# Layer 1's second value projection of the memory moves from the start of its mixer to the end of layer 0's expert phase, with changes to the slot ring and to the engine of the weight split

A Trainium2 kernel in Tile, reviewed for correctness before it was run.

## The reference

~~~python
import jax
import jax.numpy as jnp
from jax import lax
import numpy as np
D_MODEL = 1024
BATCH = 1
SEQ = 256
DEPTH = 2
CHUNK = 64
MEM_LEN = 256
RET_HEADS = 4
RET_HD = 128
RET_W = RET_HEADS * RET_HD
ROPE_BASE = 10000.0
RWKV_HEADS = 8
RWKV_HD = 64
RWKV_W = RWKV_HEADS * RWKV_HD
W_LORA = 64
A_LORA = 64
G_LORA = 128
RWKV_GN_EPS = 64e-5
XA_HEADS = 4
XA_HD = D_MODEL // XA_HEADS
N_EXPERTS = 16
N_GROUPS = 4
EXPERTS_PER_GROUP = N_EXPERTS // N_GROUPS
TOP_K = 2
D_EXPERT = 512
ALPHA = (2 * DEPTH) ** 0.25
BETA = (8 * DEPTH) ** -0.25
LN_EPS = 1e-5
RET_COLS = 4 * RET_W
RWKV_COLS = 3 * RWKV_W + W_LORA + A_LORA + G_LORA
GATE_COLS = 2 * D_MODEL
N_IN = RET_COLS + RWKV_COLS + GATE_COLS
kernel_name = 'hybrid_retention_rwkv7_memxattn_groupmoe_deepnorm'
def layer_norm(x, g, b, eps=LN_EPS):
    xf = x.astype(jnp.float32)
    mu = jnp.mean(xf, axis=-1, keepdims=True)
    var = jnp.mean(jnp.square(xf - mu), axis=-1, keepdims=True)
    y = (xf - mu) * lax.rsqrt(var + eps)
    return (y * g.astype(jnp.float32) + b.astype(jnp.float32)).astype(x.dtype)
def group_norm(y, eps):
    yf = y.astype(jnp.float32)
    mu = jnp.mean(yf, axis=-1, keepdims=True)
    var = jnp.mean(jnp.square(yf - mu), axis=-1, keepdims=True)
    yn = (yf - mu) * lax.rsqrt(var + eps)
    return yn.reshape(*y.shape[:-2], -1).astype(y.dtype)
def rotary(t, pos):
    half = t.shape[-1] // 2
    inv_freq = ROPE_BASE ** (-jnp.arange(half, dtype=jnp.float32) / half)
    ang = pos.astype(jnp.float32)[:, None] * inv_freq[None, :]
    cos = jnp.cos(ang)[None, :, None, :].astype(t.dtype)
    sin = jnp.sin(ang)[None, :, None, :].astype(t.dtype)
    t1, t2 = t[..., :half], t[..., half:]
    return jnp.concatenate([t1 * cos - t2 * sin, t1 * sin + t2 * cos], axis=-1)
def retention(q, k, v):
    B, S, H, hd = q.shape
    N = S // CHUNK
    dt = q.dtype
    log_gamma = jnp.log(1.0 - 2.0 ** (-5.0 - jnp.arange(H, dtype=jnp.float32)))
    c = jnp.arange(CHUNK, dtype=jnp.float32)
    inner_mask = jnp.exp(log_gamma[:, None, None] * jnp.abs(c[:, None] - c[None, :])).astype(dt)
    k_decay = jnp.exp(log_gamma[:, None] * (CHUNK - 1 - c)).astype(dt)
    q_decay = jnp.exp(log_gamma[:, None] * (c + 1.0)).astype(dt)
    n = jnp.arange(N, dtype=jnp.float32)
    dn = n[:, None] - 1.0 - n[None, :]
    chunk_decay = jnp.where(dn >= 0, jnp.exp(log_gamma[:, None, None] * CHUNK * jnp.maximum(dn, 0.0)), 0.0).astype(dt)
    to_chunks = lambda t: t.reshape(B, N, CHUNK, H, hd).transpose(0, 3, 1, 2, 4)
    qc, kc, vc = to_chunks(q), to_chunks(k * hd ** -0.5), to_chunks(v)
    scores = jnp.einsum('bhncd,bhnmd->bhncm', qc, kc) * inner_mask[:, None]
    inner = jnp.einsum('bhncm,bhnme->bhnce', scores, vc)
    kv = jnp.einsum('bhncd,bhnce->bhnde', kc * k_decay[:, None, :, None], vc)
    state_in = jnp.einsum('hni,bhide->bhnde', chunk_decay, kv)
    cross = jnp.einsum('bhncd,bhnde->bhnce', qc * q_decay[:, None, :, None], state_in)
    y = inner + cross
    return y.transpose(0, 2, 3, 1, 4).reshape(B, S, H, hd)
def token_shift(p, mu):
    prev = jnp.pad(p[:, :-1], ((0, 0), (1, 0), (0, 0)))
    return p + mu * (prev - p)
def rwkv7_time_mix(p, w_up, w0, a_up, a0, g_up, k_k, k_a, r_k, ln_g, ln_b):
    B, S, _ = p.shape
    dt = p.dtype
    r, k, v, dw, da, dg = jnp.split(
        p, [RWKV_W, 2 * RWKV_W, 3 * RWKV_W, 3 * RWKV_W + W_LORA, 3 * RWKV_W + W_LORA + A_LORA], axis=-1)
    w_log = -jax.nn.softplus(-(w0 + jnp.tanh(dw) @ w_up)) - 0.5
    decay = jnp.exp(-jnp.exp(w_log.astype(jnp.float32))).astype(dt)
    a = jax.nn.sigmoid(a0 + da @ a_up)
    g = jax.nn.sigmoid(dg) @ g_up
    heads = lambda t: t.reshape(B, S, RWKV_HEADS, RWKV_HD)
    kk = heads(k * k_k).astype(jnp.float32)
    kk = (kk / jnp.maximum(jnp.linalg.norm(kk, axis=-1, keepdims=True), 1e-12)).astype(dt)
    k = k * (1.0 + (a - 1.0) * k_a)
    r_h, k_h, v_h, a_h, w_h = heads(r), heads(k), heads(v), heads(a), heads(decay)
    def step(state, inp):
        r_t, w_t, k_t, v_t, kk_t, a_t = inp
        sa = jnp.einsum('bhvk,bhk->bhv', state, -kk_t)
        state = (state * w_t[:, :, None, :]
                 + sa[..., None] * (kk_t * a_t)[:, :, None, :]
                 + v_t[..., None] * k_t[:, :, None, :])
        return state, jnp.einsum('bhvk,bhk->bhv', state, r_t)
    time_major = lambda t: jnp.swapaxes(t, 0, 1).astype(dt)
    s0 = jnp.zeros((B, RWKV_HEADS, RWKV_HD, RWKV_HD), dt)
    _, y = lax.scan(step, s0, (time_major(r_h), time_major(w_h), time_major(k_h),
                               time_major(v_h), time_major(kk), time_major(a_h)))
    y = jnp.swapaxes(y, 0, 1)
    y = group_norm(y, RWKV_GN_EPS) * ln_g + ln_b
    bonus = jnp.sum(r_h * k_h * r_k, axis=-1, keepdims=True) * v_h
    return (y + bonus.reshape(B, S, RWKV_W)) * g
def hybrid_mixer(x, w_in, ret_gn_g, rwkv_mu, rwkv_w_up, rwkv_w0, rwkv_a_up, rwkv_a0, rwkv_g_up,
                 rwkv_k_k, rwkv_k_a, rwkv_r_k, rwkv_ln_g, rwkv_ln_b, w_ret_up, w_rwkv_up, w_out):
    B, S, _ = x.shape
    p = x @ w_in
    p_ret = p[..., :RET_COLS]
    p_rwkv = p[..., RET_COLS:RET_COLS + RWKV_COLS]
    p_gate = p[..., RET_COLS + RWKV_COLS:]
    q, k, v, g = jnp.split(p_ret, 4, axis=-1)
    heads = lambda t: t.reshape(B, S, RET_HEADS, RET_HD)
    pos = jnp.arange(S)
    y_ret = retention(rotary(heads(q), pos), rotary(heads(k), pos), heads(v))
    y_ret = jax.nn.silu(g) * (group_norm(y_ret, LN_EPS) * ret_gn_g)
    y_rwkv = rwkv7_time_mix(token_shift(p_rwkv, rwkv_mu), rwkv_w_up, rwkv_w0, rwkv_a_up, rwkv_a0,
                            rwkv_g_up, rwkv_k_k, rwkv_k_a, rwkv_r_k, rwkv_ln_g, rwkv_ln_b)
    gate_ret, gate_rwkv = jnp.split(jax.nn.sigmoid(p_gate), 2, axis=-1)
    merged = gate_ret * (y_ret @ w_ret_up) + gate_rwkv * (y_rwkv @ w_rwkv_up)
    return merged @ w_out
def memory_cross_attention(x, mem, wq, wkv, wo):
    B, S, _ = x.shape
    M = mem.shape[1]
    q = (x @ wq).reshape(B, S, XA_HEADS, XA_HD)
    k, v = jnp.split(mem @ wkv, 2, axis=-1)
    k = k.reshape(B, M, XA_HEADS, XA_HD)
    v = v.reshape(B, M, XA_HEADS, XA_HD)
    s = jnp.einsum('bshd,bmhd->bhsm', q, k).astype(jnp.float32) * XA_HD ** -0.5
    probs = jax.nn.softmax(s, axis=-1).astype(x.dtype)
    o = jnp.einsum('bhsm,bmhd->bshd', probs, v).reshape(B, S, D_MODEL)
    return o @ wo
def grouped_moe(x, router_w, router_bias, w_gate, w_up, w_down):
    B, S, D = x.shape
    t = x.reshape(-1, D)
    affinity = jax.nn.sigmoid((t @ router_w).astype(jnp.float32))
    choice = affinity + router_bias.astype(jnp.float32)
    group_score = jnp.sum(lax.top_k(choice.reshape(-1, N_GROUPS, EXPERTS_PER_GROUP), TOP_K)[0], axis=-1)
    best_group = jnp.argmax(group_score, axis=-1)
    in_group = (jnp.arange(N_EXPERTS) // EXPERTS_PER_GROUP)[None, :] == best_group[:, None]
    _, idx = lax.top_k(jnp.where(in_group, choice, -jnp.inf), TOP_K)
    wts = jnp.take_along_axis(affinity, idx, axis=-1)
    wts = wts / jnp.sum(wts, axis=-1, keepdims=True)
    combine = jnp.sum(jax.nn.one_hot(idx, N_EXPERTS, dtype=jnp.float32) * wts[..., None], axis=1).astype(x.dtype)
    y = jnp.zeros_like(t)
    for e in range(N_EXPERTS):
        h = jax.nn.silu(t @ w_gate[e]) * (t @ w_up[e])
        y = y + combine[:, e:e + 1] * (h @ w_down[e])
    return y.reshape(B, S, D)
def setup_inputs(seed: int = 0) -> dict:
    key = jax.random.key(seed)
    ks = iter(jax.random.split(key, 48))
    nrm = lambda shape, scale: scale * jax.random.normal(next(ks), shape, jnp.float32)
    L = DEPTH
    return {
        'x': nrm((BATCH, SEQ, D_MODEL), 1.0),
        'mem': nrm((BATCH, MEM_LEN, D_MODEL), 1.0),
        'ln_in_g': 1.0 + nrm((D_MODEL,), 0.02),
        'ln_in_b': nrm((D_MODEL,), 0.02),
        'router_w': nrm((D_MODEL, N_EXPERTS), D_MODEL ** -0.5),
        'router_bias': nrm((N_EXPERTS,), 0.01),
        'w_in': nrm((L, D_MODEL, N_IN), D_MODEL ** -0.5),
        'ret_gn_g': 1.0 + nrm((L, RET_W), 0.02),
        'rwkv_mu': jax.random.uniform(next(ks), (L, RWKV_COLS), jnp.float32),
        'rwkv_w_up': nrm((L, W_LORA, RWKV_W), 0.5 * W_LORA ** -0.5),
        'rwkv_w0': jnp.linspace(-6.0, -1.0, RWKV_W, dtype=jnp.float32)[None, :] + nrm((L, RWKV_W), 0.1),
        'rwkv_a_up': nrm((L, A_LORA, RWKV_W), 0.5 * A_LORA ** -0.5),
        'rwkv_a0': nrm((L, RWKV_W), 0.1),
        'rwkv_g_up': nrm((L, G_LORA, RWKV_W), G_LORA ** -0.5),
        'rwkv_k_k': 0.85 + nrm((L, RWKV_W), 0.05),
        'rwkv_k_a': 1.0 + nrm((L, RWKV_W), 0.05),
        'rwkv_r_k': nrm((L, RWKV_HEADS, RWKV_HD), 0.1),
        'rwkv_ln_g': 1.0 + nrm((L, RWKV_W), 0.02),
        'rwkv_ln_b': nrm((L, RWKV_W), 0.02),
        'w_ret_up': nrm((L, RET_W, D_MODEL), RET_W ** -0.5),
        'w_rwkv_up': nrm((L, RWKV_W, D_MODEL), RWKV_W ** -0.5),
        'w_out': nrm((L, D_MODEL, D_MODEL), BETA * D_MODEL ** -0.5),
        'ln1_g': 1.0 + nrm((L, D_MODEL), 0.02),
        'ln1_b': nrm((L, D_MODEL), 0.02),
        'xa_wq': nrm((L, D_MODEL, D_MODEL), D_MODEL ** -0.5),
        'xa_wkv': nrm((L, D_MODEL, 2 * D_MODEL), D_MODEL ** -0.5),
        'xa_wo': nrm((L, D_MODEL, D_MODEL), BETA * D_MODEL ** -0.5),
        'ln2_g': 1.0 + nrm((L, D_MODEL), 0.02),
        'ln2_b': nrm((L, D_MODEL), 0.02),
        'moe_w_gate': nrm((L, N_EXPERTS, D_MODEL, D_EXPERT), D_MODEL ** -0.5),
        'moe_w_up': nrm((L, N_EXPERTS, D_MODEL, D_EXPERT), D_MODEL ** -0.5),
        'moe_w_down': nrm((L, N_EXPERTS, D_EXPERT, D_MODEL), BETA * D_EXPERT ** -0.5),
        'ln3_g': 1.0 + nrm((L, D_MODEL), 0.02),
        'ln3_b': nrm((L, D_MODEL), 0.02),
    }
def reference(x, mem, ln_in_g, ln_in_b, router_w, router_bias, w_in, ret_gn_g, rwkv_mu, rwkv_w_up,
              rwkv_w0, rwkv_a_up, rwkv_a0, rwkv_g_up, rwkv_k_k, rwkv_k_a, rwkv_r_k, rwkv_ln_g, rwkv_ln_b,
              w_ret_up, w_rwkv_up, w_out, ln1_g, ln1_b, xa_wq, xa_wkv, xa_wo, ln2_g, ln2_b,
              moe_w_gate, moe_w_up, moe_w_down, ln3_g, ln3_b):
    x = layer_norm(x, ln_in_g, ln_in_b)
    for l in range(DEPTH):
        h = hybrid_mixer(x, w_in[l], ret_gn_g[l], rwkv_mu[l], rwkv_w_up[l], rwkv_w0[l], rwkv_a_up[l],
                         rwkv_a0[l], rwkv_g_up[l], rwkv_k_k[l], rwkv_k_a[l], rwkv_r_k[l], rwkv_ln_g[l],
                         rwkv_ln_b[l], w_ret_up[l], w_rwkv_up[l], w_out[l])
        x = layer_norm(ALPHA * x + h, ln1_g[l], ln1_b[l])
        h = memory_cross_attention(x, mem, xa_wq[l], xa_wkv[l], xa_wo[l])
        x = layer_norm(ALPHA * x + h, ln2_g[l], ln2_b[l])
        h = grouped_moe(x, router_w, router_bias, moe_w_gate[l], moe_w_up[l], moe_w_down[l])
        x = layer_norm(ALPHA * x + h, ln3_g[l], ln3_b[l])
    return x
_drawn_inputs = setup_inputs
def setup_inputs(seed=0):
    import zlib
    import numpy as np
    out = dict(_drawn_inputs(seed))
    spreads = {}
    factors = {'ret_gn_g': 3.206,
     'rwkv_w_up': 3.009,
     'rwkv_a0': 3.744,
     'rwkv_k_k': 8.0,
     'rwkv_ln_g': 6.409,
     'rwkv_ln_b': 3.221}
    for name, (base, spread) in spreads.items():
        noise = np.random.default_rng([zlib.crc32(name.encode()), seed]).standard_normal(out[name].shape)
        drawn = base * np.exp(spread * noise) if base else spread * noise
        out[name] = jnp.asarray(drawn.astype(out[name].dtype))
    for name, factor in factors.items():
        out[name] = (out[name] * factor).astype(out[name].dtype)
    return out
~~~

## The kernel before

This version passed the check below.

Parts that the change does not touch are left out, as marked.

~~~python
import math
from contextlib import ExitStack
from itertools import chain
import numpy as np
import concourse.bass as bass
import concourse.tile as tile
from concourse import mybir
F32 = mybir.dt.float32
F32R = mybir.dt.float32r
BF16 = mybir.dt.bfloat16
I32 = mybir.dt.int32
AF = mybir.ActivationFunctionType
OP = mybir.AluOpType
AX = mybir.AxisListType
PSUM = bass.MemoryType.PSUM
L = 2
S = 256
D = 1024
DK = D // 128
CH = 64
NE = 16
NP = NE // 2
FE = 512
CAP = 64
RET_W = 512
RW_W = 512
RET_COLS = 4 * RET_W
RW_COLS = 3 * RW_W + 256
GATE0 = RET_COLS + RW_COLS
NMORE = 5
NEXTRA = 4
NQ = 0
NM = 1
W2 = 8
NXE = 6
PREP = 6
REST = 3
PREPF = 3
OUTF = 0
FILL = ((3,) * 2 + (2,) * 6 + (2,) * 4 + (0,) * 14,
        (1,) * 2 + (3,) * 6 + (1,) * 4 + (0,) * 14)
ALPHA = float((2 * L) ** 0.25)
LN_EPS = 1e-5
GN_EPS = 64e-5
WSCALE = math.exp(-0.5)
V_MU, V_W0, V_A0, V_KK, V_KA, V_RK, V_LG, V_LB, V_GN = 0, 14, 18, 22, 26, 30, 34, 38, 42
NVEC = 46
def _constants():
# ... lines 49 to 88 left out
    always = ["ident", "tri", "i64", "id16", "id64", "desc", "tie"]
    return pack(always), pack([k for k in c if k not in always])
(CONST, COFF), (MIXC, MOFF) = _constants()
def flat(ap):
    n = len(ap.shape) - 1
    names = " ".join("abcdefg"[:n])
    return ap.rearrange(f"p {names} -> p ({names})") if n > 1 else ap
def DQ(nc):
    return nc.sync
class Build:
    def __init__(self, tc, a, taps=None, layers=L, stop=None):
        self.tc, self.nc, self.a, self.taps, self.layers, self.stop = tc, tc.nc, a, taps or {}, layers, stop
        self.ahead = []
    def tap(self, name, ap):
        if name in self.taps:
            self.nc.sync.dma_start(out=self.taps[name], in_=ap)
    def mm(self, out, lhsT, rhs, start, stop):
        self.nc.tensor.matmul(out, lhsT, rhs, start=start, stop=stop, skip_group_check=True)
    def tr(self, out, in_):
        k = in_.shape[0]
        self.nc.tensor.transpose(out, in_, self.c["ident"][:k, :k])
    def split(self, src, hi, lo, eng=None):
        self.nc.scalar.copy(out=hi, in_=src)
        (eng or self.nc.vector).tensor_sub(out=lo, in0=src, in1=hi)
    def behind(self, ins):
        return self.tc.issue_after(ins.ins)
    def slot(self, shape):
        pool, name, bufs = self.ring[0]
        self.ring = self.ring[1:] + self.ring[:1]
        return pool.tile(shape, F32, name=name, tag=name, bufs=bufs)
    def fetch(self, src, shape):
        raw = self.slot(shape)
        self.nc.sync.dma_start(out=raw, in_=src)
        return raw
    def prefetch(self, pieces):
        for src, shape in pieces:
            self.ahead.append((src, self.fetch(src, shape)))
    def take(self, src, shape):
        if self.ahead:
            want, raw = self.ahead.pop(0)
            assert str(want) == str(src)
        else:
            raw = self.fetch(src, shape)
        return raw
    def weights(self, src, shape):
        raw = self.take(src, shape)
        n = shape[1] // 2
        for j in range(2):
            w = self.wpool.tile([128, 2, n, shape[2]], F32R, name="wh", tag="wh", bufs=self.nhi)
            hi, lo = w[:, 0], w[:, 1]
            self.split(flat(raw[:, j * n:j * n + n, :]), flat(hi), flat(lo))
            yield hi, lo
    def cols(self, w, c0, n=256):
        return self.weights(*self.piece(w, 0, w.shape[0] // 128, c0, n))
    def rows(self, w, k0, nk, c0, n):
        return self.weights(*self.piece(w, k0, nk, c0, n))
    @staticmethod
    def piece(w, k0, nk, c0, n):
        return w.rearrange("(k p) c -> p k c", p=128)[:, k0:k0 + nk, c0:c0 + n], [128, nk, n]
    @staticmethod
    def finish(steps):
        while True:
            try:
# ... lines 152 to 164 left out
    def dense_col(self, ps, w, x, nk):
        xh, xl = x
        n = nk // 2
        for q, (hi, lo) in enumerate(w):
            for i in range(n):
                k = q * n + i
                for cb in range(2):
                    s = slice(cb * 128, cb * 128 + 128)
                    first, last = k == 0 and cb == 0, k == nk - 1
                    self.mm(ps[:, cb, :], hi[:, i, s], xh[:, k, :], first, False)
                    self.mm(ps[:, cb, :], hi[:, i, s], xl[:, k, :], False, False)
                    self.mm(ps[:, cb, :], lo[:, i, s], xh[:, k, :], False, last)
                if i % (n // 2) == n // 2 - 1:
                    yield
    def dense_nat(self, ps, w, x, k0, nk, first, last):
        xh, xl = x
        n = nk // 2
        for q, (hi, lo) in enumerate(w):
            for tb in range(2):
                t = slice(tb * 128, tb * 128 + 128)
                for i in range(n):
                    j = q * n + i
                    f, l = first and j == 0, last and j == nk - 1
                    self.mm(ps[tb], xh[:, k0 + j, t], hi[:, i, :], f, False)
                    self.mm(ps[tb], xh[:, k0 + j, t], lo[:, i, :], False, False)
                    self.mm(ps[tb], xl[:, k0 + j, t], hi[:, i, :], False, l)
                yield
    def transposed(self, x, xT=None):
        xT = xT or [self.xt.tile([128, DK, 256], F32R, name=f"xT{i}") for i in range(2)]
        for k in range(0, DK, 2):
            ps = self.tp([128, 2, 2, 128])
            for j in range(2):
                for tb in range(2):
                    self.tr(ps[:, j, tb, :], x[:, tb, (k + j) * 128:(k + j + 1) * 128])
            self.split(flat(ps), flat(xT[0][:, k:k + 2, :]), flat(xT[1][:, k:k + 2, :]))
        return xT
    def root(self, v, shape):
        nc = self.nc
        n = math.prod(shape[1:])
        i = self.small.tile([128, n], I32, name="rti")
        y = self.small.tile([128, n], F32, name="rty")
        e = self.small.tile([128, n], F32, name="rte")
# ... lines 207 to 220 left out
    def layer_norm(self, src, gb, out, eps=LN_EPS):
        nc = self.nc
        st = [self.small.tile([128, 2, 6], F32, name="lnst") for _ in range(2)]
        mv, v, n, e, y = (self.small.tile([128, 2, i], F32, name=f"ln{k}") for k, i in zip("mvney", (2, 1, 1, 1, 1)))
        i = self.small.tile([128, 2], I32, name="lni")
# ... lines 226 to 246 left out
    def run(self):
        tc, nc, a = self.tc, self.nc, self.a
        with ExitStack() as ctx:
            const = ctx.enter_context(tc.tile_pool(name="const", bufs=1))
            self.wpool = ctx.enter_context(tc.tile_pool(name="weights", bufs=1))
            self.small = ctx.enter_context(tc.tile_pool(name="small", bufs=2))
            self.xp = ctx.enter_context(tc.tile_pool(name="x", bufs=1))
            self.xt = ctx.enter_context(tc.tile_pool(name="xt", bufs=1))
            self.aux = ctx.enter_context(tc.tile_pool(name="aux", bufs=1))
            self.pp = ctx.enter_context(tc.tile_pool(name="psum", bufs=1, space=PSUM))
            self.dram = ctx.enter_context(tc.tile_pool(name="spill", bufs=1, space=bass.MemoryType.DRAM))
            self.spilled = {}
            self.blkin = self.dram.tile([64, 1040], F32, name="blkin")
            self.blkout = self.dram.tile([64, 1040], F32, name="blkout")
            self.nraw, self.nhi, self.nq = 3, 3, 8
            self.ring = [(self.wpool, "raw", self.nraw)] * self.nraw
            cst = const.tile(list(CONST.shape), F32, name="cst")
            nc.sync.dma_start(out=cst[:, 0:128], in_=a["const"][:, 0:128])
            self.ones = const.tile([128, 128], F32, name="ones")
            nc.vector.memset(self.ones, 1.0)
            self.c = {k: cst[:, i:j] for k, (i, j) in COFF.items()}
            self.rw = const.tile([128, DK, 2, NE], F32R, name="rw")
            self.rbias = const.tile([128, NE], F32, name="rbias")
            self.identr = const.tile([128, 128], F32R, name="identr")
            self.cst = cst
            x = None
            for l in range(self.layers):
                x = self.moe(l, *self.mixer_cross(l, x))
            for j in range(2):
# ... lines 276 to 278 left out
    def first(self, fp):
        nc, a = self.nc, self.a
        self.dense_tag = self.turn_tag = "b", 4
        warm = fp.tile([128, 512], BF16, name="warm")
        nc.vector.memset(warm, 1.0)
        mem = fp.tile([128, 2, D], F32, name="mem")
        for tb in range(2):
            nc.sync.dma_start(out=mem[:, tb, :], in_=a["mem"][tb * 128:tb * 128 + 128, :])
        w = a["xa_wkv"][0]
        self.prefetch([self.piece(w, 0, DK, j * 256, 256) for j in range(2)])
        x0 = fp.tile([128, 2, D], F32, name="t")
        for tb in range(2):
            nc.sync.dma_start(out=x0[:, tb, :], in_=a["x"][tb * 128:tb * 128 + 128, :])
        gb = self.norm(a["ln_in_g"], a["ln_in_b"], fp.tile([128, 2, D], F32, name="gb"))
        mT = self.memory(mem)
        ps = self.tp([128, 512])
        for _ in range(W2):
            self.mm(ps, warm[:, 0:128], warm, True, True)
        self.spill_keys(0, mT)
        nc.scalar.copy(out=self.identr, in_=self.c["ident"])
        x = self.xp.tile([128, 2, D], F32, name="x")
# ... lines 300 to 302 left out
    def acc(self):
        tag, bufs = self.dense_tag
        return self.pp.tile([128, 2, 256], F32, name="acc", tag=tag, bufs=bufs)
    def rk(self, shape):
        return self.pp.tile(list(shape), F32, name="rk", tag="b", bufs=4)
    def tp(self, shape):
        tag, bufs = self.turn_tag
        return self.pp.tile(list(shape), F32, name="tp", tag=tag, bufs=bufs)
    def nat_steps(self, w, c0, xT):
        ps = [flat(self.acc()) for _ in range(2)]
        for hf in range(2):
            yield from self.dense_nat(ps, self.rows(w, hf * 4, 4, c0, 512), xT, hf * 4, 4, hf == 0, hf == 1)
        return ps
    def nat(self, w, c0, xT):
        return self.finish(self.nat_steps(w, c0, xT))
    def col_steps(self, w, c0, xT, nk):
        ps = self.acc()
        yield from self.dense_col(ps, self.cols(w, c0), xT, nk)
        return ps
    def col(self, w, c0, xT, nk=DK):
        return self.finish(self.col_steps(w, c0, xT, nk))
    def project(self, w, xT, x, g, b):
        nc = self.nc
        gb = self.norm(g, b)
        for jc in range(2):
            ps = self.nat(w, jc * 512, xT)
            for tb in range(2):
                s = slice(jc * 512, jc * 512 + 512)
                nc.vector.scalar_tensor_tensor(out=x[:, tb, s], in0=x[:, tb, s], scalar=ALPHA, in1=ps[tb],
                                               op0=OP.mult, op1=OP.add)
        return gb
    def mixer_cross(self, l, x):
        tc, a, aux = self.tc, self.a, self.aux
        with ExitStack() as ctx:
            mp = ctx.enter_context(tc.tile_pool(name="mix", bufs=1))
            x = self.mixer(l, x, mp, ctx)
        with ExitStack() as ctx:
            self.extra = ExitStack()
            extra = self.extra.enter_context(tc.tile_pool(name="extra", bufs=1))
            self.ring = self.ring + [(extra, "raw4", NEXTRA)] * NEXTRA + ([(aux, "A", 2)] * 2 if l + 1 == self.layers else [])
            cp = ctx.enter_context(tc.tile_pool(name="cross", bufs=1))
            mem = self.cross(l, x, cp)
        return x, mem
    def mixer(self, l, x, mp, ctx):
        tc, nc, a, aux = self.tc, self.nc, self.a, self.aux
        if l == 0:
            with tc.tile_pool(name="first", bufs=1) as fp:
                x = self.first(fp)
        self.turn_tag = "a", 2
        xT = self.transposed(x)
        if l:
            self.dense_tag = self.turn_tag = "b", 4
            self.spill_values(l, self.memory(), 1)
        self.dense_tag, self.turn_tag = ("c", 2), ("a", 2)
        w = a["w_in"][l]
        self.prefetch([self.piece(w, 0, DK, RET_COLS + i, 256) for i in (1536, 512)])
        kept = self.dram.tile([128, 2, D], F32, name="kept")
        nc.gpsimd.dma_start(out=kept, in_=x)
        if l == 0:
            nc.sync.dma_start(out=self.cst[:, 128:], in_=a["const"][:, 128:])
            zero = mp.tile([64, 1040], F32, name="zero", tag="yo")
            nc.gpsimd.memset(zero, 0.0)
            nc.sync.dma_start(out=self.blkout, in_=zero)
            nc.sync.dma_start(out=self.rbias, in_=a["router_bias"].partition_broadcast(128))
            rwf = self.small.tile([128, DK, NE], F32, name="rwf", bufs=1)
            nc.sync.dma_start(out=rwf, in_=a["router"])
            self.split(rwf, self.rw[:, :, 0, :], self.rw[:, :, 1, :])
        yo = mp.tile([128, 2, 4, 256], F32, name="yo")
        mc = mp.tile(list(MIXC.shape), F32, name="mixc")
        nc.sync.dma_start(out=mc, in_=a["mixc"])
        self.c.update({k: mc[:, i:j] for k, (i, j) in MOFF.items()})
        vec = mp.tile([128, NVEC], F32, name="vec")
        nc.sync.dma_start(out=vec, in_=a["vecs"][l])
        omm = mp.tile([128, 14], F32, name="omm")
        self.rest = mp.tile([128, 4], F32, name="rest")
# ... lines 378 to 380 left out
        with tc.tile_pool(name="rw", bufs=1) as rw:
            self.rwkv(l, xT, vec, omm, rw, yo[:, 1], self.others(l, xT, vec, mp, aux, yo[:, 0], gates))
        self.finish(self.filler)
        self.tail = ExitStack()
        more = self.tail.enter_context(tc.tile_pool(name="more", bufs=1, side="right"))
        self.ring = self.ring + [(more, "raw2", NMORE)] * NMORE
        lp = ctx.enter_context(tc.tile_pool(name="late", bufs=1))
        xr = lp.tile([128, 2, D], F32, name="xr")
        nc.sync.dma_start(out=xr, in_=kept)
        ys = [lp.tile([128, 2, 4, 256], F32R, name=f"ys{i}") for i in range(2)]
        for i in range(2):
            self.split(flat(yo[:, i]), flat(ys[0][:, i]), flat(ys[1][:, i]))
        mT = [lp.tile([128, 8, 256], F32R, name=f"mT{i}") for i in range(2)]
        for j in range(4):
            parts = []
            for g, up in enumerate((a["w_ret_up"][l], a["w_rwkv_up"][l])):
                pu = self.col(up, j * 256, (ys[0][:, g], ys[1][:, g]), 4)
                sg = aux.tile([128, 2, 256], F32, name="sg", bufs=3)
# ... lines 399 to 401 left out
            nc.vector.tensor_add(out=flat(m), in0=flat(parts[0]), in1=flat(parts[1]))
            self.split(flat(m), flat(mT[0][:, 2 * j:2 * j + 2, :]), flat(mT[1][:, 2 * j:2 * j + 2, :]))
        gb = self.project(a["w_out"][l], mT, xr, a["ln1_g"][l], a["ln1_b"][l])
        x = self.xp.tile([128, 2, D], F32, name="x")
        self.layer_norm(lambda tb, j: xr[:, tb, j * 512:j * 512 + 512], gb, x)
        self.tap("ln1", x)
        return x
    def cross(self, l, x, cp):
        nc, a = self.nc, self.a
        normed = self.normed
        wq, wkv = ([self.piece(a["xa_wq"][l], 0, DK, j * 256, 256) for j in range(4)],
                   [[self.piece(a["xa_wkv"][l], hf * 4, 4, D + jc * 512, 512) for hf in range(2)] for jc in range(2)])
        self.prefetch(wq if l else wkv[0] + wq + wkv[1])
        mem = self.memory() if l + 1 < self.layers else None
        kT = cp.tile([128, 8, 256], F32, name="kT", tag="k")
        nc.sync.dma_start(out=kT, in_=self.spilled["k", l])
        vv = cp.tile([128, 2, D], F32, name="vv")
        for jc in range(2):
            s = slice(jc * 512, jc * 512 + 512)
            if l:
                nc.sync.dma_start(out=vv[:, :, s], in_=self.spilled["v", l, jc])
            elif jc == 0:
                self.values(l, mem, jc, vv[:, :, s])
        xT = self.transposed(x)
        qT = cp.tile([128, 8, 256], F32, name="qT", tag="q")
        pr = []
        for j in range(4):
            with self.behind(normed) if j < NQ else ExitStack():
                ps = self.col(a["xa_wq"][l], j * 256, xT)
            nc.scalar.copy(out=flat(qT[:, 2 * j:2 * j + 2, :]), in_=flat(ps))
            pr.append(self.probs(j, qT, kT, cp))
        if not l:
            self.values(l, mem, 1, vv[:, :, 512:1024])
        oT = [cp.tile([128, 8, 256], F32R, name=f"oT{i}", tag=t) for i, t in enumerate("kq")]
# ... lines 436 to 438 left out
        self.layer_norm(lambda tb, j: x[:, tb, j * 512:j * 512 + 512], gb, x)
        if l + 1 < self.layers:
            self.spill_keys(l + 1, mem)
        self.tap("ln2", x)
        return mem
    def others(self, l, xT, vec, mp, aux, yo, gates):
# ... lines 445 to 450 left out
        gates.append(self.xp.tile([128, 8, 256], F32, name="x"))
# ... lines 452 to 454 left out
        gates.append(aux.tile([128, 8, 256], F32, name="gate", tag="A", bufs=2))
        yield from gate(1)
    def retention(self, l, xT, vec, mp, aux, yo):
        nc, a, c = self.nc, self.a, self.c
        w_in = a["w_in"][l]
        vg = aux.tile([128, 2, 2, 512], F32, name="vg", tag="A", bufs=2)
# ... lines 461 to 468 left out
        qk = aux.tile([128, 2, 4, 256], F32, name="qk", tag="A", bufs=2)
        for i in range(2):
            ps = yield from self.nat_steps(w_in, i * 512, xT)
            for tb in range(2):
                raw = mp.tile([128, 4, 2, 64], F32, name="rq", bufs=2)
                nc.scalar.copy(out=flat(raw), in_=ps[tb])
                o = mp.tile([128, 4, 2, 64], F32, name="rqo")
                cos = c["cos"][:, None, tb * 64:tb * 64 + 64].to_broadcast([128, 4, 64])
                sin = c["sin"][:, None, tb * 64:tb * 64 + 64].to_broadcast([128, 4, 64])
                for half, eng in ((0, nc.vector), (1, nc.gpsimd)):
                    m1 = mp.tile([128, 4, 64], F32, name=f"rm{half}")
# ... lines 480 to 490 left out
    def retained(self, qT, kT, v, gs, vec, mp, yo):
        nc, c = self.nc, self.c
        py = [self.acc().rearrange("p a (b e) -> p (a b) e", b=2) for _ in range(2)]
        for h in range(4):
# ... lines 495 to 497 left out
            st = mp.tile([128, 384], F32, name="rst")
# ... lines 499 to 505 left out
        yn = [mp.tile([128, 512], F32, name="ryn", tag="rq", bufs=2) for _ in range(2)]
        for tb in range(2):
            st = self.small.tile([128, 4, 6], F32, name="gnst")
            mv = self.small.tile([128, 4, 2], F32, name="gnmv")
# ... lines 510 to 512 left out
            v4 = self.small.tile([128, 4], F32, name="gnv")
# ... lines 514 to 530 left out
    def shifted(self, w, c0, xT, vec, omm, mu0, out):
        nc = self.nc
        ps = yield from self.col_steps(w, c0, xT, DK)
        pad = self.aux.tile([128, 2, 257], F32, name="pad", tag="sg", bufs=3)
# ... lines 535 to 540 left out
    def rwkv(self, l, xT, vec, omm, rw, yo, others):
        nc, a, c = self.nc, self.a, self.c
        w_in = a["w_in"][l]
        lora = rw.tile([128, 2, 256], F32, name="lora")
        self.finish(self.shifted(w_in, RET_COLS + 1536, xT, vec, omm, 12, lora))
        wa = rw.tile([128, 512], F32, name="wa", bufs=1)
# ... lines 547 to 550 left out
        krv = [[rw.tile([128, 2, 256], F32, name=n, tag=n, bufs=2) for n in ("k", "r", "v")] for _ in range(2)]
        ready = []
        def projected(hf):
            for o, out in zip((512, 0, 1024), krv[hf]):
                yield from self.shifted(w_in, RET_COLS + hf * 256 + o, xT, vec, omm, o // 128 + 2 * hf, out)
# ... lines 556 to 560 left out
        for hf in range(2):
# ... lines 562 to 578 left out
            if hf == 0:
                if ops[1] is None:
                    ops[1] = self.finish(prep)
                gu = rw.tile([128, 512], F32, name="gu", tag="wa", bufs=1)
# ... lines 583 to 586 left out
    def rwkv_operands(self, hf, k, r, v, vec, rw, lora, wa):
# ... lines 588 to 590 left out
        def q(name):
            return rw.tile([128, 2, 256], F32, name=name, tag="q", bufs=self.nq)
        def temp(name):
            return self.aux.tile([128, 2, 256], F32, name=name, tag="sg", bufs=3)
        def keep(name):
            return rw.tile([128, 2, 256], F32, name=name, tag="p", bufs=4)
# ... lines 597 to 610 left out
        P = keep("P")
# ... lines 612 to 636 left out
    def head_root(self, sq, ps, least, eps):
# ... lines 638 to 642 left out
        v = self.small.tile([128, 2, 4], F32, name="hrv")
# ... lines 644 to 655 left out
    def rwkv_out(self, hf, yT, bonus, vec, rw, yo, lora, gu):
# ... lines 657 to 659 left out
        sq = self.aux.tile([128, 2, 256], F32, name="sq", tag="sg", bufs=3)
# ... lines 661 to 676 left out
    def invert(self, rw):
# ... lines 678 to 680 left out
        m, o = rw.tile([64, 16, 16], F32, name="blkM", tag="xb", bufs=2), rw.tile([64, 16, 16], F32, name="blkO", tag="blkO")
        tmp = rw.tile([64, 15, 15], F32, name="blkT", tag="Yt", bufs=2)
# ... lines 683 to 700 left out
    def rwkv_pair(self, rw, pair, kk, al, k, r, v, P, Pm, Pi):
        nc, c = self.nc, self.c
        half = [slice(0, 64), slice(64, 128)]
        def T(name, n, bufs=2, tag=None):
            return rw.tile([128, 4, n], F32, name=name, tag=tag or name, bufs=bufs)
        def ch(t):
            return t.rearrange("p (c t) -> p c t", c=4)
        stk = rw.tile([128, 4, 2, 2, 64], F32, name="stk", bufs=2)
# ... lines 709 to 750 left out
        for lv in range(2):
            yield
            xb = T("xb", 64)
            nc.gpsimd.tensor_mul(out=xb, in0=mab, in1=tm[lv])
            py = self.rk([128, 4, 64])
            per(py, xb, tt)
# ... lines 757 to 761 left out
            if lv == 0:
# ... lines 763 to 770 left out
                uv, sv = (rw.tile([128, 4, 2, 64], F32, name=n, bufs=2) for n in ("uv", "sv"))
# ... lines 772 to 774 left out
                for o, h in enumerate(half):
                    x = half[1 - o]
                    for cc in range(2):
                        nc.scalar.copy(out=uv[x, :, o].rearrange("p (q c) v -> p q c v", c=2)[:, :, cc, :],
                                       in_=pt[cc * 64:cc * 64 + 64, :, o * 64:o * 64 + 64])
                    nc.gpsimd.tensor_copy(out=sv[x, :, o], in_=uv[x, :, o])
                    nc.gpsimd.memset(sv[h, 0, o], 0.0)
            else:
                for h in half:
                    nc.vector.tensor_add(out=sd[h, :, h], in0=st[h], in1=pz[h, 0])
        for n in range(4):
# ... lines 786 to 788 left out
            gg = rw.tile([128, 64], F32, name="gg", bufs=2)
# ... lines 790 to 809 left out
    def memory(self, there=None):
        nc, a, pool = self.nc, self.a, self.aux
        mT = [pool.tile([128, 8, 256], F32R, name="memT", tag="A", bufs=2) for n in range(2)]
        for k in range(0, DK, 2):
            if there is not None:
                mem = there[:, :, k * 128:k * 128 + 256]
            else:
                mem = pool.tile([128, 2, 256], F32, name="sg", bufs=3)
                nc.sync.dma_start(out=mem, in_=a["mem"].rearrange("(b p) d -> p b d", p=128)[:, :, k * 128:k * 128 + 256])
            ps = self.tp([128, 2, 2, 128])
            for j in range(2):
                for tb in range(2):
                    self.tr(ps[:, j, tb, :], mem[:, tb, j * 128:j * 128 + 128])
            self.split(flat(ps), flat(mT[0][:, k:k + 2, :]), flat(mT[1][:, k:k + 2, :]))
        return mT
    def spill_keys(self, l, mT):
        nc = self.nc
        out = self.spilled["k", l] = self.dram.tile([128, 8, 256], F32, name=f"keys{l}")
        for j in range(4):
            ps = self.col(self.a["xa_wkv"][l], j * 256, mT)
            k = self.aux.tile([128, 2, 256], F32, name="sg", bufs=3)
            nc.scalar.copy(out=k, in_=ps)
            nc.scalar.dma_start(out=out[:, 2 * j:2 * j + 2, :], in_=k)
    def spill_values(self, l, mT, jc):
        nc = self.nc
        out = self.spilled["v", l, jc] = self.dram.tile([128, 2, 512], F32, name=f"values{l}{jc}")
        ps = self.nat(self.a["xa_wkv"][l], D + jc * 512, mT)
        for tb in range(2):
            v = self.aux.tile([128, 512], F32, name="sg", bufs=3)
            nc.scalar.copy(out=v, in_=ps[tb])
            nc.scalar.dma_start(out=out[:, tb, :], in_=v)
    def values(self, l, mT, jc, v):
        ps = self.nat(self.a["xa_wkv"][l], D + jc * 512, mT)
        for tb in range(2):
            self.nc.scalar.copy(out=v[:, tb, :], in_=ps[tb])
    def probs(self, h, qT, kT, lp):
# ... lines 846 to 850 left out
        mx = self.small.tile([128, 2], F32, name="mx")
        nc.vector.tensor_reduce(out=mx, in_=ps, axis=AX.X, op=OP.max)
        nc.vector.tensor_scalar(out=mx, in0=mx, scalar1=-1.0 / 16, scalar2=None, op0=OP.mult)
        pr = lp.tile([128, 2, 256], F32, name="pr", bufs=4)
        sm = self.small.tile([128, 2], F32, name="sm")
# ... lines 856 to 862 left out
    def attend(self, h, pr, vv, oT, lp):
# ... lines 864 to 868 left out
        pT = lp.tile([128, 2, 256], F32, name="pT", bufs=2)
        nc.vector.tensor_copy(out=flat(pT), in_=flat(pt))
        po = self.rk([128, 2, 256])
        for db in range(2):
            for mb in range(2):
                s = slice(h * 256 + db * 128, h * 256 + db * 128 + 128)
                self.mm(po[:, db, :], vv[:, mb, s], pT[:, mb, :], mb == 0, mb == 1)
        self.split(flat(po), flat(oT[0][:, 2 * h:2 * h + 2, :]), flat(oT[1][:, 2 * h:2 * h + 2, :]))
    def route(self, xT, rp, mo, lp):
        nc, c = self.nc, self.c
        def R(name, shape=(128, 2, NE), pool=rp):
            return pool.tile(list(shape), F32, name=name, bufs=1)
        aff = R("aff")
        ps = self.pp.tile([2 * NE, 256], F32, name="g", tag="b", bufs=4)
# ... lines 883 to 886 left out
        big = mo.tile([128, 512], F32, name="big", tag="xe", bufs=NXE)
        lg = big[0:2 * NE, 0:256]
        nc.vector.tensor_copy(out=lg, in_=ps)
        z = self.pp.tile([128, 2, NE], F32, name="g", tag="b", bufs=4)
# ... lines 891 to 922 left out
        ps = self.pp.tile([128, 2, NE], F32, name="g", tag="b", bufs=4)
# ... lines 924 to 933 left out
        cws = mo.tile([128, 2, NE, 2], F32R, name="cws", bufs=1)
        self.split(cw, cws[:, :, :, 0], cws[:, :, :, 1])
        over, ovc = R("over"), R("ovc", (128, 1))
        nc.vector.tensor_scalar(out=over, in0=rank, scalar1=CAP + 0.5, scalar2=None, op0=OP.is_gt)
        nc.vector.tensor_reduce(out=ovc, in_=over, axis=AX.XY, op=OP.add)
        ps = self.pp.tile([1, 1], F32, name="g", tag="b", bufs=4)
        self.mm(ps, ovc, self.ones[:, 0:1], True, True)
        flag = self.small.tile([1, 1], I32, name="flag", bufs=1)
# ... lines 942 to 945 left out
    def moe(self, l, x, mem):
        tc, nc, a, c = self.tc, self.nc, self.a, self.c
        wg, wu, wd = a["moe_w_gate"][l], a["moe_w_up"][l], a["moe_w_down"][l]
        py = [[self.pp.tile([128, 512], F32, name="y", tag="a", bufs=2) for _ in range(2)]]
        with ExitStack() as ctx:
            mo = ctx.enter_context(tc.tile_pool(name="moe", bufs=1))
            with tc.tile_pool(name="route", bufs=1) as rp:
                rx = []
                for k in range(0, DK, 2):
                    ps = self.pp.tile([128, 2, 2, 128], F32, name="g", tag="b", bufs=4)
# ... lines 956 to 958 left out
                    if k % 4 == 0:
                        t = self.wpool.tile([128, 2, 2, 2, 256], F32R, name="rx", tag="wh", bufs=self.nhi)
                    rx.append([t[:, k // 2 % 2, i] for i in range(2)])
                    self.split(flat(ps), flat(rx[-1][0]), flat(rx[-1][1]))
                rank, cws, cover, flag = self.route(rx, rp, mo, self.small)
            xs = [self.xt.tile([128, 2, D], F32R, name=f"xs{i}", tag=f"xT{i}") for i in range(2)]
            for tb in range(2):
                self.split(x[:, tb, :], xs[0][:, tb, :], xs[1][:, tb, :])
            if l + 1 < self.layers:
                self.spill_values(l + 1, mem, 0)
            self.ring = self.ring + [(self.wpool, "wh", self.nhi)] * self.nhi + [(self.xp, "x", 1)] + ([(self.aux, "A", 2)] * 2 if l + 1 < self.layers else [])
            py.append([self.pp.tile([128, 512], F32, name="y", tag="c", bufs=2) for _ in range(2)])
            for tb in range(2):
                for jc in range(2):
                    for i in range(2):
                        self.mm(py[tb][jc], self.identr, xs[i][:, tb, jc * 512:jc * 512 + 512], i == 0, False)
            lists, acts, ys = {}, {}, {}
            step = self.gather(mo, 0, xs, rank, cws, lists)
            self.finish(step)
            for p in range(NP + 2):
                if p < NP:
                    if p % 2 == 0 and p < NP - 2:
                        step = self.gather(mo, p // 2 + 1, xs, rank, cws, lists)
                    xe = lists[p // 2][0]
                    with self.behind(self.onehot) if p == 0 and NM > 0 else ExitStack():
                        ps = self.experts_in(wg, p, xe)
                    act = mo.tile([128, 512], F32, name="act", bufs=2)
                    nc.scalar.activation(act, ps, AF.Silu)
                    acts[p] = act
                    if p % 2 == 0:
                        for _ in range(2):
                            next(step, None)
                if 1 <= p <= NP:
                    hT = self.expert_mid(mo, acts.pop(p - 1))
                if p < NP:
                    if p >= 2:
                        self.combine(p - 2, ys.pop(p - 2), lists[(p - 2) // 2][1][:, p % 2], py)
                    ps = self.experts_in(wu, p, xe)
                    nc.vector.tensor_mul(out=act, in0=act, in1=ps)
                    if p % 2:
                        self.finish(step)
                    else:
                        for _ in range(2):
                            next(step, None)
                if 1 <= p <= NP:
                    pd = self.experts_out(wd, p - 1, hT)
                    if p == NP:
                        self.combine(p - 2, ys.pop(p - 2), lists[(p - 2) // 2][1][:, p % 2], py)
                    ys[p - 1] = self.weighed(mo, pd, lists[(p - 1) // 2][2][:, (p - 1) % 2:(p - 1) % 2 + 1])
                if p == NP + 1:
                    self.combine(p - 2, ys.pop(p - 2), lists[(p - 2) // 2][1][:, p % 2], py)
        self.extra.close()
        self.ring = [r for r in self.ring if r[1] == "raw2"]
        gb = self.norm(a["ln3_g"][l], a["ln3_b"][l])
        self.ring = [(self.wpool, "raw", self.nraw)] * self.nraw
        if l + 1 < self.layers:
            w = a["xa_wkv"][l + 1]
            self.prefetch([self.piece(w, hf * 4, 4, D + 512, 512) for hf in range(2)])
        n = nc.values_load(flag[0:1, 0:1], min_val=0, max_val=2 * S)
        with tc.If(n > 0):
            self.overflow(l, xs, py, cover)
        x = self.xp.tile([128, 2, D], F32, name="x")
        self.layer_norm(lambda tb, j: py[tb][j], gb, x, LN_EPS / ALPHA ** 2)
        self.tail.close()
        self.tap("ln3", x)
        return x
    def gather(self, mo, g, xs, rank, cws, lists):
        nc, c = self.nc, self.c
        oh = mo.tile([128, 2, 4, 64], F32R, name="oh", bufs=1)
# ... lines 1028 to 1030 left out
        def columns(k0):
            t = mo.tile([128, 2, 4, 64], F32, name="xe", tag="xe", bufs=NXE)
            ps = self.pp.tile([128, 2, 4, 64], F32, name="g", tag="b", bufs=4)
# ... lines 1034 to 1038 left out
            if k0 % 4:
                nc.vector.tensor_copy(out=flat(t), in_=flat(ps))
            else:
                nc.scalar.copy(out=flat(t), in_=flat(ps))
            xe.append(t)
# ... lines 1044 to 1046 left out
        ohT = mo.tile([128, 2, 256], F32R, name="ohT", bufs=2)
        ps = self.pp.tile([128, 2, 2, 128], F32, name="g", tag="b", bufs=4)
# ... lines 1049 to 1053 left out
        ps = self.pp.tile([128, 2, 2], F32, name="g", tag="b", bufs=4)
# ... lines 1055 to 1059 left out
        ws = self.small.tile([128, 2], F32, name="ws")
# ... lines 1061 to 1065 left out
    def experts_in(self, w, p, xe):
        ps = self.pp.tile([128, 512], F32, name="g", tag="b", bufs=4)
        for hf in range(2):
            raw = [self.take(*self.piece(w[2 * p + o], hf * 4, 4, 0, FE)) for o in range(2)]
            for k in range(4):
                t = xe[hf * 2 + k // 2]
                for o in range(2):
                    self.mm(ps[o * 64:o * 64 + 64, :], t[:, k % 2, 2 * (p % 2) + o], raw[o][:, k, :], hf == 0 and k == 0, hf == 1 and k == 3)
        return ps
    def expert_mid(self, mo, g):
        ps = self.pp.tile([128, 4, 128], F32, name="g", tag="b", bufs=4)
        for f in range(4):
            self.tr(ps[:, f, :], g[:, f * 128:f * 128 + 128])
        hT = mo.tile([128, 4, 128], F32, name="hT", bufs=1)
        self.nc.vector.tensor_copy(out=flat(hT), in_=flat(ps))
        return hT
    def experts_out(self, wd, p, hT):
        pd = [self.pp.tile([128, 512], F32, name="g", tag="b", bufs=4) for _ in range(2)]
        for hf in range(2):
            raw = [self.take(*self.piece(wd[2 * p + o], hf * 2, 2, 0, D)) for o in range(2)]
            for jc in range(2):
                for j in range(2):
                    for o in range(2):
                        self.mm(pd[jc][o * 64:o * 64 + 64, :], hT[:, hf * 2 + j, o * 64:o * 64 + 64], raw[o][:, j, jc * 512:jc * 512 + 512],
                                hf == 0 and j == 0, hf == 1 and j == 1)
        return pd
    def weighed(self, mo, y, ws):
        nc = self.nc
        out = []
        for jc in range(2):
            yh = mo.tile([128, 512], F32R, name="yh", bufs=2)
            yl = mo.tile([128, 512], F32R, name="yl", bufs=2)
            nc.scalar.activation(yh, y[jc], AF.Copy, scale=ws)
            nc.vector.scalar_tensor_tensor(out=yl, in0=y[jc], scalar=ws, in1=yh, op0=OP.mult, op1=OP.subtract)
            out.append((yh, yl))
        return out
    def combine(self, p, y, ohT, py):
        for jc in range(2):
            for tb in range(2):
                o = ohT[:, tb * 128:tb * 128 + 128]
                self.mm(py[tb][jc], o, y[jc][0], False, False)
                self.mm(py[tb][jc], o, y[jc][1], False, p == NP - 1)
    def overflow(self, l, xs, py, cover):
        tc, nc, a = self.tc, self.nc, self.a
        pp = self.pp
        with tc.tile_pool(name="ov", bufs=1) as op:
            x = op.tile([128, 2, D], F32, name="ox")
            nc.vector.tensor_add(out=flat(x), in0=flat(xs[0]).bitcast(F32), in1=flat(xs[1]).bitcast(F32))
            xT = op.tile([128, DK, 256], F32, name="oxT")
            for k in range(0, DK, 2):
                ps = pp.tile([128, 2, 2, 128], F32, name="otp", tag="b", bufs=4)
# ... lines 1117 to 1120 left out
            with tc.For_i(0, NE, 1) as e:
                wd = op.tile([128, 4, D], F32, name="owd")
                nc.sync.dma_start(out=wd, in_=a["moe_w_down"][l].rearrange("e (k p) f -> e p k f", p=128)[bass.ds(e, 1)].rearrange("o p k f -> (o p) k f"))
                cf = op.tile([128, 2, 1], F32, name="ocf")
                nc.vector.tensor_copy(out=cf, in_=cover[:, :, bass.ds(e, 1)])
                hT = op.tile([128, 4, 256], F32, name="ohT")
                for fh in range(2):
                    w = []
                    for n in ("moe_w_gate", "moe_w_up"):
                        wt = op.tile([128, DK, FE // 2], F32, name="ow" + n[-2:])
                        nc.sync.dma_start(out=wt, in_=a[n][l].rearrange("e (k p) f -> e p k f", p=128)[bass.ds(e, 1)].rearrange("o p k f -> (o p) k f")[:, :, fh * 256:fh * 256 + 256])
                        w.append(wt)
                    for f in range(2):
                        s = slice(f * 128, f * 128 + 128)
                        pg = pp.tile([128, 2, 256], F32, name="og", tag="b", bufs=4)
# ... lines 1136 to 1140 left out
                for tb in range(2):
                    for jc in range(2):
                        s = slice(jc * 512, jc * 512 + 512)
                        po = pp.tile([128, 512], F32, name="oo", tag="b", bufs=4)
                        for f in range(4):
                            self.mm(po, hT[:, f, tb * 128:tb * 128 + 128], wd[:, f, s], f == 0, f == 3)
                        o = self.aux.tile([128, 512], F32, name="oy", tag="sg", bufs=3)
                        nc.scalar.activation(o, po, AF.Copy, scale=cf[:, tb, :])
                        nc.vector.tensor_add(out=py[tb][jc], in0=py[tb][jc], in1=o)
_WHOLE = ["x", "mem", "ln_in_g", "ln_in_b", "router_w", "router_bias", "w_in", "rwkv_w_up", "rwkv_a_up", "rwkv_g_up",
          "w_ret_up", "w_rwkv_up", "w_out", "ln1_g", "ln1_b", "xa_wq", "xa_wkv", "xa_wo", "ln2_g", "ln2_b",
          "moe_w_gate", "moe_w_up", "moe_w_down", "ln3_g", "ln3_b"]
_VECS = ["rwkv_mu", "rwkv_w0", "rwkv_a0", "rwkv_k_k", "rwkv_k_a", "rwkv_r_k", "rwkv_ln_g", "rwkv_ln_b", "ret_gn_g"]
# ... lines 1154 to 1162 left out
def kernel(**inputs):
# ... lines 1164 to 1167 left out
    for n, v in layout(inputs).items():
        arrays[f"in_{n}_dram"] = v
        a[n] = nc.dram_tensor(f"in_{n}_dram", v.shape, mybir.dt.from_np(v.dtype), kind="ExternalInput").ap()
    a["out"] = nc.dram_tensor("out_0_dram", (S, D), F32, kind="ExternalOutput").ap()
# ... lines 1172 to 1176 left out
~~~

## The change

The last quarter of layer 1's cross-attention keys and values was computed at the start of layer 1's mixer. This version transposes the memory during the last expert steps of layer 0 and runs the projection beside the closing layer norm, so that TensorE has work while VectorE normalises. To free space, the slots `A`, `wh`, `raw` and `x` leave the weight ring a few expert pairs early. The low half of the weight split goes to GpSimd for the second half of the contraction, which relieves VectorE.

~~~diff
--- before.py
+++ after.py
@@ -98,8 +98,9 @@
 class Build:
     def __init__(self, tc, a, taps=None, layers=L, stop=None):
         self.tc, self.nc, self.a, self.taps, self.layers, self.stop = tc, tc.nc, a, taps or {}, layers, stop
         self.ahead = []
+        self.lower = None
     def tap(self, name, ap):
         if name in self.taps:
             self.nc.sync.dma_start(out=self.taps[name], in_=ap)
     def mm(self, out, lhsT, rhs, start, stop):
@@ -135,9 +136,9 @@
         n = shape[1] // 2
         for j in range(2):
             w = self.wpool.tile([128, 2, n, shape[2]], F32R, name="wh", tag="wh", bufs=self.nhi)
             hi, lo = w[:, 0], w[:, 1]
-            self.split(flat(raw[:, j * n:j * n + n, :]), flat(hi), flat(lo))
+            self.split(flat(raw[:, j * n:j * n + n, :]), flat(hi), flat(lo), self.lower)
             yield hi, lo
     def cols(self, w, c0, n=256):
         return self.weights(*self.piece(w, 0, w.shape[0] // 128, c0, n))
     def rows(self, w, k0, nk, c0, n):
@@ -307,15 +308,17 @@
         return self.pp.tile(list(shape), F32, name="rk", tag="b", bufs=4)
     def tp(self, shape):
         tag, bufs = self.turn_tag
         return self.pp.tile(list(shape), F32, name="tp", tag=tag, bufs=bufs)
-    def nat_steps(self, w, c0, xT):
+    def nat_steps(self, w, c0, xT, lower=None):
         ps = [flat(self.acc()) for _ in range(2)]
         for hf in range(2):
+            self.lower = lower if hf else None
             yield from self.dense_nat(ps, self.rows(w, hf * 4, 4, c0, 512), xT, hf * 4, 4, hf == 0, hf == 1)
+        self.lower = None
         return ps
-    def nat(self, w, c0, xT):
-        return self.finish(self.nat_steps(w, c0, xT))
+    def nat(self, w, c0, xT, lower=None):
+        return self.finish(self.nat_steps(w, c0, xT, lower))
     def col_steps(self, w, c0, xT, nk):
         ps = self.acc()
         yield from self.dense_col(ps, self.cols(w, c0), xT, nk)
         return ps
@@ -349,11 +352,8 @@
             with tc.tile_pool(name="first", bufs=1) as fp:
                 x = self.first(fp)
         self.turn_tag = "a", 2
         xT = self.transposed(x)
-        if l:
-            self.dense_tag = self.turn_tag = "b", 4
-            self.spill_values(l, self.memory(), 1)
         self.dense_tag, self.turn_tag = ("c", 2), ("a", 2)
         w = a["w_in"][l]
         self.prefetch([self.piece(w, 0, DK, RET_COLS + i, 256) for i in (1536, 512)])
         kept = self.dram.tile([128, 2, D], F32, name="kept")
@@ -832,9 +832,9 @@
             nc.scalar.dma_start(out=out[:, 2 * j:2 * j + 2, :], in_=k)
     def spill_values(self, l, mT, jc):
         nc = self.nc
         out = self.spilled["v", l, jc] = self.dram.tile([128, 2, 512], F32, name=f"values{l}{jc}")
-        ps = self.nat(self.a["xa_wkv"][l], D + jc * 512, mT)
+        ps = self.nat(self.a["xa_wkv"][l], D + jc * 512, mT, nc.gpsimd if jc else None)
         for tb in range(2):
             v = self.aux.tile([128, 512], F32, name="sg", bufs=3)
             nc.scalar.copy(out=v, in_=ps[tb])
             nc.scalar.dma_start(out=out[:, tb, :], in_=v)
@@ -987,8 +987,13 @@
                     acts[p] = act
                     if p % 2 == 0:
                         for _ in range(2):
                             next(step, None)
+                if l + 1 < self.layers:
+                    if p in (NP - 3, NP - 2):
+                        self.ring = [r for r in self.ring if r[1] not in (("A", "wh") if p == NP - 3 else ("raw", "x"))]
+                    if p == NP:
+                        mT = self.memory()
                 if 1 <= p <= NP:
                     hT = self.expert_mid(mo, acts.pop(p - 1))
                 if p < NP:
                     if p >= 2:
@@ -1016,8 +1021,10 @@
             self.prefetch([self.piece(w, hf * 4, 4, D + 512, 512) for hf in range(2)])
         n = nc.values_load(flag[0:1, 0:1], min_val=0, max_val=2 * S)
         with tc.If(n > 0):
             self.overflow(l, xs, py, cover)
+        if l + 1 < self.layers:
+            self.spill_values(l + 1, mT, 1)
         x = self.xp.tile([128, 2, D], F32, name="x")
         self.layer_norm(lambda tb, j: py[tb][j], gb, x, LN_EPS / ALPHA ** 2)
         self.tail.close()
         self.tap("ln3", x)
~~~

## The check

The check is the build for the chip, then a run in the instruction-level simulator with its race detector on. The run must end, and the outputs must be finite and agree with the reference within bounds. The ways it can end:

A. it passes
B. a data race: two accesses to the same memory (SBUF, PSUM or DRAM) that nothing orders, a PSUM bank conflict among them
C. a semaphore race: a wait that different increments can meet, or an increment or clear that is not ordered with a wait and can change what the wait sees
D. deadlock or hang: instructions wait on each other for ever, whether the build finds the cycle, the simulator stops, or the run times out
E. NaN or inf turns up in an output or on the way
F. wrong values: finite, but they differ from the reference by more than the check allows
G. a read of memory that was never written or still holds another tile's data, or an access out of bounds
H. the build refuses the kernel: no space, an operand or instruction that the hardware rules do not allow, or a check of the builder such as low-precision accumulation
I. the chip stops the program with an error

## The review, before the run

**PSUM tags of the moved code (least trusted).** The removed block set `self.dense_tag = self.turn_tag = "b", 4` before calling `memory()` and `spill_values`. The new call sites in `moe` set no tag. The last visible assignment before them is in layer 0's mixer: `self.dense_tag, self.turn_tag = ("c", 2), ("a", 2)`. No later visible line changes it, and the three lines left out of `cross` fit the `attend` loop and `project`.

The older code agrees. `moe` names `tag="b"` explicitly for every transient PSUM tile. It also creates the `c` half of `py` only after `spill_values(l + 1, mem, 0)`, as it would if `acc()` used `c`.

The counts with these tags are as follows:
- `py[0]` is two tiles of tag `a`, which has `bufs=2`. They are first written by the `identr` matmuls before the expert loop. They are last used by the final `layer_norm`, with `overflow` adding into them on the way. Both `a` slots are therefore taken through the whole loop.
- At `p == NP`, `mT = self.memory()` asks `self.tp` for four `a` tiles. None can start until a `py[0]` tile is released.
- `memory()` loads four chunks into `sg`, which has `bufs=3`. Three loads fit. The fourth needs chunk 0 transposed, and that needs an `a` slot.
- `overflow` writes `oy` with `tag="sg", bufs=3`, which comes after those four in tag order. It must finish before `layer_norm` reads `py`.

The cycle is: `tp` waits for the release of `py[0]`, which waits for `layer_norm`, which waits for the `If`. The `If` waits for an `sg` slot behind chunk 3, and chunk 3 waits for `tp`. Moving ready work around cannot break it. The `If` being skipped at run time does not help either, because slots are assigned at build.

`spill_values(l + 1, mT, 1)` after the `If` has a milder form. Its two `acc` tiles of tag `c` wait for `py[1]`. `layer_norm` does not depend on them, so this alone would only delay the work.

If a line left out puts both tags on `b`, the four transposes merely take turns with the experts' `g` tiles and the build goes through. That is the main route to a pass.

**SBUF slots.**
- `A`: the earlier `memT` pair is last read by `spill_values(..., 0)`, then the two slots serve as weight buffers. They leave the ring at `p == NP - 3`, before the new `memT` pair at `p == NP`. Safe.
- `wh`: three slots leave the ring at the same point and are next used by `weights()`. Safe.
- `raw` and `x` leave at `NP - 2`. Nine slots remain, five `raw2` and four `raw4`, enough for the two live pieces per step. The new `x` waits only for the last weights in that slot.
- `extra.close()` still follows the last use of `raw4`.

**Prefetch order.** The two pieces of `xa_wkv[1]` at column `D + 512` are queued before the `If`. `rows(w, hf * 4, 4, c0, 512)` takes them in that order, so the assertion in `take` holds and `ahead` is empty for the next mixer.

**GpSimd split.** Source, `hi` and `lo` are all in SBUF, so the ban on PSUM access does not apply. The shape and dtypes are those of the VectorE form. `self.lower` is set per half and cleared at the end; `nat` runs to completion, so no interleaved generator sees it.

**Values and races.** The same products are summed in the same order. `self.spilled["v", 1, 1]` is filled before layer 1's `cross` reads it. Tile orders all of these accesses, and no manual semaphore is added. No unwritten bytes are read: all eight `memT` blocks are written by the loop over `k`.

Chances: A 0.26, B 0.01, C 0.01, D 0.66, E 0.01, F 0.02, G 0.01, H 0.02, I 0.00.

Forecast: D.

## The result

The version deadlocked.

~~~text
DeadlockException: Deadlock detected!
Tile sg_5629 (needed by I-5630, InstDMACopy from kernel.py::818) is waiting for a slot of tag 'sg' (without tag= or offset=, a tile's tag is its name) of pool 'aux' (bufs=3); all of that tag's slots are held by sg_5602, sg_5611, sg_5620.
Tile tp_5604 (needed by I-5605, InstMatmult from kernel.py::110) is waiting for a slot of tag 'a' of pool 'psum' (bufs=2); all of that tag's slots are held by y_4384, y_4385.
Tile wh_5931 (needed by I-5932, InstTensorCopy from kernel.py::112) is waiting for a slot of tag 'wh' (without tag= or offset=, a tile's tag is its name) of pool 'weights' (bufs=3); all of that tag's slots are held by wh_5886, wh_5901, wh_5916.
Tile raw_6175 (needed by I-6176, InstDMACopy from kernel.py::122) is waiting for a slot of tag 'raw' (without tag= or offset=, a tile's tag is its name) of pool 'weights' (bufs=3); all of that tag's slots are held by raw_5702, raw_6022, raw_6024.
If the tiles on a line above must be live at the same time, raise bufs= for their tag or give some of them another tag.
  line 1179, in kernel: with tile.TileContext(nc) as tc:
~~~

## The repair

A later version passed the same check. Against the failing version:

~~~diff
--- before.py
+++ after.py
@@ -986,18 +986,19 @@
                     nc.scalar.activation(act, ps, AF.Silu)
                     acts[p] = act
                     if p % 2 == 0:
                         for _ in range(2):
                             next(step, None)
                 if l + 1 < self.layers:
                     if p in (NP - 3, NP - 2):
                         self.ring = [r for r in self.ring if r[1] not in (("A", "wh") if p == NP - 3 else ("raw", "x"))]
                     if p == NP:
+                        self.dense_tag = self.turn_tag = "b", 4
                         mT = self.memory()
                 if 1 <= p <= NP:
                     hT = self.expert_mid(mo, acts.pop(p - 1))
                 if p < NP:
                     if p >= 2:
                         self.combine(p - 2, ys.pop(p - 2), lists[(p - 2) // 2][1][:, p % 2], py)
                     ps = self.experts_in(wu, p, xe)
                     nc.vector.tensor_mul(out=act, in0=act, in1=ps)
                     if p % 2:
~~~

## Why

**The lines.** The removed block in `mixer` set `self.dense_tag = self.turn_tag = "b", 4` before it called `memory()` and `spill_values`. The new calls, `mT = self.memory()` and `self.spill_values(l + 1, mT, 1)`, stand in `moe` without that assignment. They inherit `self.dense_tag, self.turn_tag = ("c", 2), ("a", 2)` from layer 0's mixer. The message confirms tag `a` for `tp`.

**Code order.** `py[0]` is two `y` tiles with `tag="a", bufs=2`, first written by the `identr` matmuls before the expert loop. The message names them as y_4384 and y_4385. `memory()` follows at `p == NP`. After it come the prefetch, the `If` with `overflow`, the projection and the final `layer_norm`. That norm is the last reader of `py`, so both `a` slots stay taken until after the point where `tp` asks for one.

**The count.** Each pass of `memory()` makes one `sg` tile, one DMA, one `tp` tile, four transposes and two split instructions, nine numbers in all. So sg_5602, sg_5611, sg_5620 and sg_5629 are chunks 0 to 3, and tp_5604 belongs to chunk 0. Three chunks fill `sg` (`bufs=3`). Chunk 0 cannot be released until its transposes write tp_5604, so chunk 3 waits.

**How the circle closes.** The message shows that tp waits for `y`. Why `y` is never released has to be read from the code:
- `layer_norm` reads `py` after `nc.vector.tensor_add(out=py[tb][jc], in0=py[tb][jc], in1=o)` in `overflow`.
- That `o` is an `sg` tile, and its first write comes after chunk 3 in the order of the tag.
- Chunk 3 waits for chunk 0, chunk 0 waits for tp, and tp waits for `y`.

**The other two lines of the message are followers.** In the projection each half of a weight piece takes one `wh` tile, two split instructions and twelve matmuls, fifteen numbers. So wh_5886, wh_5901, wh_5916 and wh_5931 are its four halves. The first three hold the slots because their matmuls need `mT`. raw_5702 must be the second prefetched piece, since the first has been split completely. raw_6022 and raw_6024 fit the next mixer's prefetch, and raw_6175 queues behind them.

**The repair.** It adds `self.dense_tag = self.turn_tag = "b", 4` just before `mT = self.memory()`. The `turn_tag` half removes the cycle. The four `tp` tiles now take turns with the experts' short-lived `g` tiles in four slots, so the transposes no longer need `py` to end. Chunk 3 and then `oy` get their `sg` slots. This cures the cause: an order of execution now exists, and the later version passed.

The `dense_tag` half moves the projection's accumulators off `c`, which `py[1]` holds until the same norm. By the code as printed, that wait would only delay the projection past `layer_norm`, because the norm does not read its result. Whether `turn_tag` alone suffices is not run. The next mixer sets both tags again, so the new values do not leak into layer 1's mixer.

The GpSimd split, the early removal of ring entries and the placing of the projection after the `If` are unchanged in the passing version, so none of them fails the check once the tags are set.

**Not settled.** The message names neither the `If` nor `oy`. The link from `y` to `sg` through `overflow` is an inference from the code, and giving `oy` its own tag is not run.

## On a chip

The fault stops the build, so no program from this version reaches a chip. The objection is nevertheless real: by the code and the message, the two `a` slots hold expert sums that `layer_norm` still has to read, and the transposes had no other slot to write to.

## The review in hindsight

The review was right in letter and in cause. The deciding step was to ask which PSUM tag the moved calls inherit: "The new call sites in `moe` set no tag." It then set the two `a` slots of `py[0]` against the four `tp` tiles and found the second link, the fourth chunk in a three-slot `sg` tag. The message prints both links, with the same tiles waiting.

The closing edge through `oy` was drawn from `tag="sg", bufs=3` in `overflow`, and the message does not print it. The review left 0.26 for a pass mainly because a line not printed might have set the tags to `b`; that doubt was fair. It did not foretell the `wh` and `raw` queues, but they follow from the same wait, and its finding that those ring changes are safe agrees with the repair, which leaves them alone.

## What to carry to other kernels

When a call moves to another place, list the object state it reads, such as a current pool tag, and find the last assignment before the new place. For each tile the moved code makes, ask who holds the slots of its tag there and whether the holder's last reader comes later in the code. Then follow that reader back, through conditional blocks too, because their tiles queue for slots in code order whether or not the block would run.
